# A change to a kernel

A Trainium2 kernel in raw Bass. Each change is traced through the code before it is run; then its result is given, and at the end why.

## The inputs

From the reference program:

~~~python
D_MODEL = 1024
BATCH = 1
SEQ = 1024
DEPTH = 1
CHUNK = 64
N_META = 16
HEAD_DIM = 64
SB_HEADS = 8
SWA_HEADS = 8
SWA_KV_HEADS = 2
SWA_GROUP = SWA_HEADS // SWA_KV_HEADS
SB_WIDTH = SB_HEADS * HEAD_DIM
SWA_WIDTH = SWA_HEADS * HEAD_DIM
SWA_KV_WIDTH = SWA_KV_HEADS * HEAD_DIM
MIX_WIDTH = SB_WIDTH + SWA_WIDTH
IN_WIDTH = 3 * SB_WIDTH + SWA_WIDTH + 2 * SWA_KV_WIDTH
IN_SPLITS = (SB_WIDTH, 2 * SB_WIDTH, 3 * SB_WIDTH, 3 * SB_WIDTH + SWA_WIDTH,
             3 * SB_WIDTH + SWA_WIDTH + SWA_KV_WIDTH)
SB_BLOCK = 128
WINDOW = 128
WINDOW_CHUNKS = WINDOW // CHUNK
ROPE_THETA = 10000.0
PEER_HEADS = 8
PEER_N_KEYS = 128
PEER_N_EXPERTS = PEER_N_KEYS * PEER_N_KEYS
PEER_KEY_DIM = 128
PEER_HALF = PEER_KEY_DIM // 2
PEER_TOPK = 16
PEER_TOKEN_BLOCK = 128
RMS_EPS = 1e-6
kernel_name = 'hybrid_stickbreak_swa_sink_peer_block'
_drawn_inputs = setup_inputs
def setup_inputs(seed: int = 0) -> dict:
    key = jax.random.key(seed)
    ks = jax.random.split(key, 16)
    f32 = jnp.float32
    nrm = lambda k, shape, s: jax.random.normal(k, shape, f32) * s
    return {
        'x': nrm(ks[0], (BATCH, SEQ, D_MODEL), 1.0),
        'meta_tokens': nrm(ks[1], (N_META, D_MODEL), 1.0),
        'ln_mix': 1.0 + nrm(ks[2], (DEPTH, D_MODEL), 0.02),
        'w_in': nrm(ks[3], (DEPTH, D_MODEL, IN_WIDTH), D_MODEL ** -0.5),
        'sb_out_norm': 1.0 + nrm(ks[4], (DEPTH, SB_WIDTH), 0.02),
        'swa_out_norm': 1.0 + nrm(ks[5], (DEPTH, SWA_WIDTH), 0.02),
        'sinks': nrm(ks[6], (DEPTH, SWA_HEADS), 0.5),
        'w_out': nrm(ks[7], (DEPTH, MIX_WIDTH, D_MODEL), MIX_WIDTH ** -0.5),
        'ln_ffn': 1.0 + nrm(ks[8], (DEPTH, D_MODEL), 0.02),
        'peer_query': nrm(ks[9], (DEPTH, D_MODEL, PEER_HEADS * PEER_KEY_DIM), D_MODEL ** -0.5),
        'peer_sub_keys': nrm(ks[10], (DEPTH, PEER_HEADS, 2, PEER_N_KEYS, PEER_HALF), PEER_HALF ** -0.5),
        'expert_u': nrm(ks[11], (DEPTH, PEER_N_EXPERTS, D_MODEL), D_MODEL ** -0.5),
        'expert_v': nrm(ks[12], (DEPTH, PEER_N_EXPERTS, D_MODEL), 0.1),
        'final_norm': 1.0 + nrm(ks[13], (D_MODEL,), 0.02),
    }
def setup_inputs(seed=0):
    import zlib
    import numpy as np
    out = dict(_drawn_inputs(seed))
    spreads = {}
    factors = {'sb_out_norm': 17.387,
     'swa_out_norm': 16.875,
     'sinks': 8.0,
     'ln_ffn': 30.244,
     'final_norm': 7.559}
    for name, (base, spread) in spreads.items():
        noise = np.random.default_rng([zlib.crc32(name.encode()), seed]).standard_normal(out[name].shape)
        drawn = base * np.exp(spread * noise) if base else spread * noise
        out[name] = __import__('jax').numpy.asarray(drawn.astype(out[name].dtype))
    for name, factor in factors.items():
        out[name] = (out[name] * factor).astype(out[name].dtype)
    return out
~~~

## The kernel

This version passes the check below. Parts that the changes do not touch are left out, as marked.

~~~python
from contextlib import ExitStack
import numpy as np
import concourse.bass as bass
from concourse import mybir
F32 = mybir.dt.float32
U32 = mybir.dt.uint32
ALU = mybir.AluOpType
ACT = mybir.ActivationFunctionType
AX = mybir.AxisListType
P = 128
D = 1024
SEQ = 1024
META = 16
HD = 64
HEADS = 8
PAIRS = HEADS // 2
DC = D // P
NT = SEQ // P
# ... lines 19 to 25 left out
EPS = 1e-6
# ... lines 27 to 29 left out
TOPK = 16
PH = 8
K = PH * TOPK
NEG = -1e30
NB = 9
GRP = 2
NG = K // GRP
# ... lines 37 to 48 left out
GW = 2 * P
# ... lines 50 to 61 left out
LATE_AT = {f: [28 + LATE_STEP[f][0] * u // LATE_STEP[f][1] for u in range(len(units))]
           for f, (g, units) in LATE.items()}
LOGS, SOFT, LATER = 2, 4, 4
# ... lines 65 to 84 left out
QA, KA, QB, VA, KV = range(5)
UNIT_KINDS = [(m, p) for p in range(PAIRS) for m in (QA, KA, VA)] + [(KV, 0), (KV, 1)] + [(QB, p) for p in range(PAIRS)]
FRONT_KINDS = [(QB, p) for p in range(PAIRS)] + [(KV, 0)] + [(m, p) for p in range(PAIRS) for m in (QA, KA)]
CHUNKS = ([(m, p, 0, 1) for m, p in FRONT_KINDS] + [(m, p, 1, 2) for m, p in UNIT_KINDS]
          + [(m, p, 2, 4) for m, p in UNIT_KINDS])
NF = len(FRONT_KINDS)
NU = len(UNIT_KINDS)
PIECES = [(m, p, tb, c) for c, (m, p, t0, t1) in enumerate(CHUNKS) for tb in range(t0, t1)]
NP = len(PIECES)
NH = NF + 3
SPARE = NF + 11
STB = 4
STAGED = [i for i, (m, p, tb, c) in enumerate(PIECES) if m == QB or tb]
# ... lines 98 to 100 left out
CHUNK_HOME = [c if c < NF else NF + ((c - NF) % 2 if c < SPARE else 1) for c in range(len(CHUNKS))]
NEXT_CHUNK = {c: next((a for a in range(max(c + 1, NF), len(CHUNKS)) if CHUNK_HOME[a] == CHUNK_HOME[c]), None)
              for c in range(NF, len(CHUNKS))}
# ... lines 104 to 113 stand in the diff
PIECE_BANK = [i % 2 for i in range(NF)] + [0, 1, 1] + [7] * (NP - NH)
PIECE_BEFORE = [max((j for j in range(i) if PIECE_BANK[j] == PIECE_BANK[i]), default=None) for i in range(NP)]
# ... lines 116 to 122 stand in the diff
    if _G == GRP * ONE_MORE:
        _free = [1] + _free
    if _G == GRP * NARROW:
        _free = [slot for slot in _free if slot not in (2, 3)]
    if _G == GRP * WIDE:
        _free = [2, 3] + _free
    SLOT.append(_free.pop(0))
# ... lines 130 to 136 stand in the diff
C_GAIN = C_WM + 2 * WIN
C_LNM = C_GAIN + 8
# ... lines 139 to 142 left out
class Own:
    def __init__(self, engine, semaphore):
        self.engine, self.semaphore, self.n = engine, semaphore, 0
    def link(self, instruction):
        self.n += 1
        instruction.then_inc(self.semaphore, 1)
        self.engine.wait_ge(self.semaphore, self.n)
    def settle(self):
        if self.n:
# ... lines 152 to 158 stand in the diff
        def sem(name):
            return ctx.enter_context(nc.semaphore(name))
        def scratch(name, shape):
            return nc.dram_tensor(name, shape, F32, kind="Internal").ap()
        def parts(region, sizes):
            at, views = 0, []
            for words in sizes:
                views.append(region[:, at:at + words])
                at += words
            return views
        def grid(view, a):
            return view.rearrange("p (a n) -> p a n", a=a)
        ps = ctx.enter_context(nc.psum_tensor("ps", [P, 8, 512], F32))
        cst = sb("cst", C_ALL)
        ident = cst[:, C_ID:C_ID + P]
        negtri = cst[:, C_TRI:C_TRI + P]
        negones = cst[:, C_ONES:C_ONES + P]
# ... lines 176 to 181 left out
        lnmix = cst[:, C_LNM:C_LNM + DC]
        ident64 = cst[:, C_ID64:C_ID64 + HALF]
        stage_v = sb("stage", D)
        oa_v = sb("oa", 2 * PAIRS * P)
# ... lines 186 to 199 stand in the diff
        wout = grid(r_wo[:, :], DC)
        r_wq = sb("r_wq", DC * D)
# ... lines 202 to 213 left out
        gid_v = sb("gid", 2 * P)
# ... lines 215 to 243 left out
        cs, ci = grid(cs_v, PH), grid(ci_v, PH)
# ... lines 245 to 254 left out
        lsp2_v, lw0_v = parts(qT_v, [512, 512])
        lsp3 = (lsp[:, 0, :, :], lsp[:, 1, :, :], grid(lsp2_v, 2))
# ... lines 257 to 263 stand in the diff
        stage = [stage_v[:, GW * u:GW * u + GW] for u in range(STB)]
        kb_first = r_wk[:, TOP_AT + 2 * 256 + 2 * PH * NC + 512 + 2 * K:TOP_AT + 2 * 256 + 2 * PH * NC + 512 + 4 * K]
# ... lines 266 to 280 left out
        epscol = small[:, 59:60]
        newton = small[:, 60:64]
# ... lines 283 to 298 stand in the diff
        stage_out = [sem(f"stage_out{i}") for i in range(STB)]
        proj_summed, proj_kept, turn_done, rope_done = (
            sem("proj_summed"), sem("proj_kept"), sem("turn_done"), sem("rope_done"))
        oa_first = sem("oa_first")
        kb_out, idx_half = sem("kb_out"), sem("idx_half")
        ob_kept, ob_summed, ob_scaled, ob_added = sem("ob_kept"), sem("ob_summed"), sem("ob_scaled"), sem("ob_added")
        q0_kept, key0_done, key0_kept, key0_read = sem("q0_kept"), sem("key0_done"), sem("key0_kept"), sem("key0_read")
        eps_set = sem("eps_set")
        lq_in, lkv_in = [sem(f"lq_in{i}") for i in range(2)], [sem(f"lkv_in{i}") for i in range(LKB)]
        lz_half, lz_ready, llog_ready, lsp_ready, ltri_done, lacc_ready, lw_ready, lw_used = (
            sem("lz_half"), sem("lz_ready"), sem("llog_ready"), sem("lsp_ready"), sem("ltri_done"),
            sem("lacc_ready"), sem("lw_ready"), sem("lw_used"))
        lo_ready = sem("lo_ready")
        wout_in, wq_in = sem("wout_in"), sem("wq_in")
        wout_scaled = sem("wout_scaled")
        tile_in, score_done, max_ready, exp_ready, p_ready = (
            sem("tile_in"), sem("score_done"), sem("max_ready"), sem("exp_ready"), sem("p_ready"))
        pt_done, pt_kept_a, pt_kept_v, ob_done, ob_ready, ssq_done, r2_ready = (
            sem("pt_done"), sem("pt_kept_a"), sem("pt_kept_v"), sem("ob_done"), sem("ob_ready"),
# ... lines 318 to 323 left out
        gate_in, gate_exp, routed = sem("gate_in"), sem("gate_exp"), sem("routed")
        rows_in = [sem(f"rows_in{i}") for i in range(NB)]
        idx_ready, dotted, diag_ready, rows_used = (
            sem("idx_ready"), sem("dotted"), sem("diag_ready"), sem("rows_used"))
        hs_in = sem("hs_in")
        gid_ready = sem("gid_ready")
        h2_copied, h2_free, h3_ready, h3_squared, out_ready, out_done = (
            sem("h2_copied"), sem("h2_free"), sem("h3_ready"), sem("h3_squared"), sem("out_ready"),
            sem("out_done"))
        passed = {}
        for name in ("pe", "act", "dve", "pool", "sp"):
            passed[name] = sem("passed_" + name)
        act_own, dve_own = sem("act_own"), sem("dve_own")
        def gate(eng, name, semaphore, value):
            eng.wait_ge(semaphore, value)
            eng.sem_inc(passed[name], 1)
        N_SIDE = 2
        block = ctx.enter_context(nc.Block())
# ... lines 342 to 362 stand in the diff
            e.dma_start(sinkb[:, :], sinks.partition_broadcast(P)).then_inc(side_in, 16)
            load_chunk(8)
            e.dma_start(grid(r_wq[:, 0:DC * VW], DC), w_v).then_inc(wv_in, 16)
            for c in range(9, NF + 2):
                load_chunk(c)
            e.dma_start(keysT[:, :, :], keys_t).then_inc(side_in, 16)
            e.dma_start(hs[:, :], x[0:P, :]).then_inc(hs_in, 16)
            e.sem_inc(h2_free, 1)
            def store_piece(i):
                m, p, tb, c = PIECES[i]
                t0 = GW * tb
                e.wait_ge(proj_kept, i + 1)
                if m == KA and tb == 0:
                    e.dma_start(lkv_dram[:, p, 0:2, 0:P], grid(k_first[:, p, 0:GW], 2)).then_inc(kf_out, 16)
                    e.dma_start(lkm_dram[:, p, :], k_first[:, p, GW:GW + META]).then_inc(kf_out, 16)
# ... lines 378 to 395 left out
            def stored(n):
                for m in range(STB):
                    e.wait_ge(stage_out[m], 16 * sum(i < n for i in STAGED[m::STB]))
            def load_window(t):
                t0 = P * t - CHUNK
                e.dma_start(qb_v, qb_dram[:, t, :, :].rearrange("p i n -> p (i n)")).then_inc(tile_in, 16)
                e.dma_start(kbcur[:, META:WIN], kb_dram[:, t0:t0 + 3 * CHUNK]).then_inc(tile_in, 16)
                e.dma_start(cs_of[:, :, META:WIN], rope_of[:, :, META + P * t:WIN + P * t]).then_inc(tile_in, 16)
                e.dma_start(vprev[META:PREV, :], vb_dram[t0:t0 + CHUNK, :]).then_inc(tile_in, 16)
# ... lines 405 to 407 left out
            for s in range(NS + 1):
                if s - 1 in PIECE_AT:
                    i = PIECE_AT[s - 1]
                    c = PIECES[i][3]
                    if c in NEXT_CHUNK:
                        e.wait_ge(proj_summed, i + 1)
# ... lines 414 to 421 stand in the diff
                if s == 13:
# ... lines 423 to 431 left out
                    for c in range(DC):
                        e.dma_start(wq[:, c, :], w_query[:, c, :]).then_inc(wq_in, 16)
# ... lines 434 to 450 left out
            def late_moves(b, first):
# ... lines 452 to 464 left out
                    load_queries(1)
# ... lines 466 to 471 stand in the diff
                    if u == 2:
                        if pairs == 2:
                            if b < STREAM_BLOCKS:
# ... lines 475 to 482 left out
                    else:
                        e.dma_start(grid(lkv[m][:, 0:META], 1), lkm_dram[:, pair_of(i), :]).then_inc(lkv_in[m], 16)
                        e.dma_start(grid(lkv[m][0:META, P:2 * P], 1), lvm_dram[:, pair_of(i), :]
                                    ).then_inc(lkv_in[m], 16)
# ... lines 487 to 495 stand in the diff
                    stored(pieces_by(NG * b + NG - 1))
# ... lines 497 to 524 left out
        def _(pool):
            g = nc.gpsimd
            g.memset(vprev[:, :], 0.0).then_inc(zeroed, 1)
            g.memset(kbcur[:, META:META + CHUNK], 0.0).then_inc(zeroed, 1)
# ... lines 529 to 539 left out
            def late_add(b, first, u):
                g_, units = LATE[first]
                i, j = units[u]
                if j < NT:
# ... lines 544 to 550 stand in the diff
            gate(pool, "pool", proj_summed, NF)
            gate(pool, "pool", lw_used, len(FIRST_UNITS))
            def add_group(b, late, u):
                at = NG * b + LATE_AT[late][u] + LATER + 4
                return LATE_AT[late][u] + LATER + (3 if NARROW <= at < WIDE else 4)
            def gathers_of(b, late=None):
                for k in range(K):
# ... lines 558 to 562 left out
                    G = K * b + k
                    if BEFORE[G] is not None:
# ... lines 565 to 574 stand in the diff
                                         ).then_inc(rows_in[SLOT[G]], 16)
                    if late is not None and k % GRP == GRP - 1:
# ... lines 577 to 582 left out
        def _(act):
            a = nc.scalar
            own = Own(act, act_own)
            link = own.link
            def log_exp_table():
                act.sem_inc(passed["act"], 1)
                a.preload_act_table_set("natural_log_exp_and_others")
            def rsqrt_of(r, sums, n):
                link(a.activation(r, sums, ACT.Ln, scale=1.0 / n, bias=epscol[0:r.shape[0], :]))
                return a.activation(r, r, ACT.Exp, scale=-0.5)
            def rsqrt_mean(r, sums, n):
                log_exp_table()
# ... lines 595 to 607 stand in the diff
                if k == 2:
# ... lines 609 to 611 left out
                    for p in range(PAIRS):
                        last = a.activation(vprev[0:META, FAR * p:FAR * p + FAR], ps[meta_rows(p), 6, P:P + FAR], ACT.Copy)
                    last.then_inc(v_kept, 1)
                else:
# ... lines 616 to 623 stand in the diff
                w = GW + META if m == KA and tb == 0 else GW
                sums = piece_sums(i, w)
                if tb == 0 and m in (QA, KA):
                    into = (q_first if m == QA else k_first)[:, p, :]
                elif tb == 0 and m == KV:
                    into = kb_first
                else:
                    s = STAGED.index(i)
                    into = stage[s % STB]
# ... lines 633 to 635 left out
                if m == QB and tb == 0:
                    a.activation(qb[:, p, :], sums[:, 0:P], ACT.Copy, scale=scale)
                    into, sums = into[:, 0:P], sums[:, P:GW]
# ... lines 639 to 679 left out
            def tile_step(step, t):
                if step == "exp":
                    act.wait_ge(max_ready, t + 1)
                    for h in range(HEADS):
                        a.activation(ssb[:, h, :], ssb[:, h, :], ACT.Exp, bias=nmx[:, h:h + 1],
                                     accum_out=rs[:, h:h + 1])
# ... lines 686 to 742 left out
                elif step[0] == "gexp":
                    h0, h1 = PARTS[t][step[1]]
                    act.wait_ge(gate_in, part_number(t, step[1]))
                    a.activation(gn[:, TOPK * h0:TOPK * h1], gn[:, TOPK * h0:TOPK * h1], ACT.Exp).then_inc(gate_exp, 1)
            at0 = {9: ["exp", ("V", 0)], 10: ["pT"], 11: [("V", 1)], 13: [("V", 2)], 14: ["ob"], 16: ["ob_r2"], 19: ["oa", "r2"],
                   20: ["h2sq"], 22: ["hnT"], 23: ["q0", "key0"], 24: [("gexp", 0)]}
# ... lines 749 to 756 stand in the diff
                    first_weights(2 * c - 1)
# ... lines 758 to 779 left out
            at = {5: "exp", 8: "pT", 10: "ob", 11: "oa", 13: "r2", 16: "h2sq", 19: "hnT", 24: ("qT", 0),
# ... lines 781 to 784 left out
            def finish(b):
# ... lines 786 to 791 left out
                rsqrt_of(r4[:, 1:2], r4[:, 0:1], D).then_inc(h3_squared, 1)
            def experts_of(b, more, late=None):
                for n in range(NG):
                    act.wait_ge(dotted, K * b + GRP * (n + 1))
                    link(a.activation(actv[:, GRP * n:GRP * n + GRP], actv[:, GRP * n:GRP * n + GRP], ACT.Gelu))
                    act.wait_ge(gid_ready, NG * b + n + 1)
                    for k in range(GRP * n, GRP * n + GRP):
                        a.activation(uv[:, SLOT[K * b + k], 0:HALF], gid[(NG * b + n) % 3][:, k % GRP, :], ACT.Copy,
                                     scale=actv[:, k:k + 1]).then_inc(diag_ready, 1)
# ... lines 801 to 804 left out
                    if more and n in (at if b else at_first):
# ... lines 806 to 811 stand in the diff
                            late_weights(b, late, u)
# ... lines 813 to 819 left out
        def _(dve):
            v = nc.vector
            own = Own(dve, dve_own)
            link = own.link
# ... lines 824 to 830 stand in the diff
                v.tensor_scalar(m, sums, 1.0 / n, EPS, ALU.mult, ALU.add)
                link(v.tensor_tensor(q, r, r, ALU.mult))
# ... lines 833 to 868 stand in the diff
                    link(i)
                    i = v.tensor_tensor(sp[:, :, c0:c0 + P], sp[:, :, c0:c0 + P],
                                        mask01.unsqueeze(1).to_broadcast([P, 2, P]), ALU.mult)
# ... lines 872 to 887 left out
            def late_softplus(b, first, u):
                g, units = LATE[first]
                r, c0, own_ = extent(g, units[u][1])
                sp = lsp3[u % 3][0:r, :, :]
# ... lines 892 to 952 left out
            def tile_step(step, t):
# ... lines 954 to 1028 left out
                elif step[0] in ("scores", "numbers"):
                    h0, h1 = PARTS[t][step[1]]
                    heads, second = slice(h0, h1), slice(PH + h0, PH + h1)
                    both, into = (topv, cs) if step[0] == "scores" else (topf, ci)
# ... lines 1033 to 1085 left out
            at = {2: "rope", 4: "mask", 6: "norm", 8: "pT", 14: "r2", 15: "h2", 17: "hn", 33: ("scores", 0), 34: ("numbers", 0),
# ... lines 1087 to 1149 left out
            def experts_of(b, more, late=None):
# ... lines 1151 to 1156 left out
                for n in range(NG + 1):
# ... lines 1158 to 1179 left out
                                late_out(b, late, i)
                    if more and n in (at if b else at_first):
# ... lines 1182 to 1187 stand in the diff
            add_rows(NT - 1)
            finish(NT - 1)
        @block.tensor
# ... lines 1191 to 1210 stand in the diff
                    pe.wait_ge(wv_in, 16)
# ... lines 1212 to 1224 left out
                last.then_inc(v_summed, 1)
            def sum_piece(i):
# ... lines 1227 to 1236 stand in the diff
                    gate(pe, "pe", proj_kept, PIECE_BEFORE[i] + 1)
                if i >= NH:
                    at = STREAM_GROUPS[i - NH]
# ... lines 1240 to 1248 left out
                if m == VA or (m, p) == (KV, 1):
                    for u in range(2):
                        for c in range(DC):
                            last = t_.matmul(piece_sums(i)[:, P * u:P * u + P], xnT[:, tb - 1, c, P * u:P * u + P],
                                             w[:, c, :], start=c == 0, stop=c == DC - 1)
# ... lines 1254 to 1259 stand in the diff
            def bank(u, r, c0, c1=GW, r0=0):
# ... lines 1261 to 1366 left out
            def spread_gain(at):
                for c in range(DC):
                    last = t_.matmul(ps[:, 4 + c // 4, P * (c % 4):P * (c % 4) + P], cst[:, at + c:at + c + 1].to_broadcast([P, P]),
                                     ident, start=True, stop=True)
                last.then_inc(gain_spread, 1)
            def tile_step(step, t):
# ... lines 1373 to 1376 left out
                elif step == "turn":
                    k0 = META if t else 0
                    if t == 0:
                        pe.wait_ge(zeroed, 2)
                        pe.wait_ge(proj_kept, 1 + PAIRS)
# ... lines 1382 to 1389 left out
                    t_.matmul(ps[:, 2 if t else 7, k0:WIN], perm, kbcur[:, k0:WIN], start=True, stop=True)
                    t_.matmul(ps[:, 6, :], perm, qb_v, start=True, stop=True).then_inc(turn_done, 1)
# ... lines 1392 to 1398 stand in the diff
                        for h in range(2):
# ... lines 1400 to 1437 left out
                elif step[0] == "mix":
# ... lines 1439 to 1441 left out
                    into = 2 + i
# ... lines 1443 to 1446 left out
                    if t == 0 and i == 2:
                        pe.wait_ge(ob_kept, 1)
                        into = 6
                    if t == 0 and i == 3:
                        pe.wait_ge(proj_kept, NF + 1)
                        into = 0
# ... lines 1453 to 1467 left out
                elif step[0] == "query":
# ... lines 1469 to 1472 left out
                    into = ps[:, 7, 0:P] if (t, h) == (0, 0) else ps[:, 4 + h // 4, P * (h % 4):P * (h % 4) + P]
# ... lines 1474 to 1499 left out
            at0 = {7: ["turn"], 8: ["scores"], 9: [("V", 0)], 10: ["pT"], 11: [("V", 1)], 13: [("V", 2)], 14: ["pv"],
                   15: ["ob_sum", ("mix", 2)], 16: [("mix", 3)], 18: [("mix", 0, 0, 2), ("mix", 1, 0, 2)],
# ... lines 1502 to 1511 stand in the diff
                    if 0 <= u < len(FIRST_UNITS):
# ... lines 1513 to 1519 left out
                if 0 <= c < len(FIRST_UNITS) // 2:
# ... lines 1521 to 1526 stand in the diff
                    if step[0] == "V":
                        sum_values(step[1])
                    else:
# ... lines 1530 to 1537 stand in the diff
            at[25].append(("keys", 0))
# ... lines 1539 to 1541 left out
            def experts_of(b, more, late=None):
                for n in range(NG):
# ... lines 1544 to 1550 left out
                    pe.wait_ge(diag_ready, K * b + GRP * n + GRP)
                    for i in range(2):
                        for j in range(GRP):
# ... lines 1554 to 1556 left out
                            if i == 1:
                                last.then_inc(rows_used, 1)
# ... lines 1559 to 1567 left out
                        spread_gain(C_FN)
# ... lines 1569 to 1574 stand in the diff
                        for u in late_units(late, n - WEIGHTS[late] - 1):
# ... lines 1576 to 1606 left out
def kernel(x, meta_tokens, ln_mix, w_in, sb_out_norm, swa_out_norm, sinks, w_out, ln_ffn, peer_query,
           peer_sub_keys, expert_u, expert_v, final_norm):
    from concourse import bacc
# ... lines 1610 to 1616 stand in the diff
    qb = qb[:, order]
    w_chunks = np.stack([rows(m[:, P * i:P * i + P]) for m in (qa, ka, qb, va) for i in range(PAIRS)] + [rows(kb), rows(vb)])
    w_out = np.concatenate([w_out[:width], w_out[width:][order]])
    gains = np.concatenate([np.asarray(sb_out_norm)[0], np.asarray(swa_out_norm)[0][order]])
    consts = constants()
    consts[:, C_GAIN:C_GAIN + 8] = gains.reshape(8, P).T
    consts[:, C_LNM:C_LNM + DC] = np.asarray(ln_mix)[0].reshape(DC, P).T
    consts[:, C_LNF:C_LNF + DC] = np.asarray(ln_ffn)[0].reshape(DC, P).T
# ... lines 1625 to 1631 stand in the diff
        ("experts", np.concatenate([np.asarray(expert_u)[0], np.asarray(expert_v)[0]], axis=1)),
# ... lines 1633 to 1642 left out
~~~

## The check

Each version is built for the chip and then run in the instruction-level simulator with its race detector on. The run must end, and the outputs must be finite and agree with the reference within bounds. A version can fail by a data race, a semaphore race, a deadlock, NaN or inf, wrong values, a read of memory that it has not written, or a refusal by the build. The simulator fills memory that was never written with NaN and refuses most reads of bytes that still belong to an earlier tile.

## Change 1, to the kernel above

~~~diff
--- before.py
+++ after.py
@@ -104,10 +104,13 @@
 FRONT_AT = list(range(13)) + [14, 17, 20]
 PIECE_AT = dict(zip(FRONT_AT, range(NH)))
 NS = 24
-STREAM_GROUPS = ([0, 1, 2, 4, 6, 7, 8, 9, 12, 20, 21, 23, 33, 35, 37]
+STREAM_GROUPS = ([0, 1, 2, 4, 6, 7, 8, 9, 12, 20, 22, 24, 33, 36, 39]
                  + [NG * b + n for b in (1, 2) for n in (0, 1, 4, 5, 8, 9, 17, 18, 21, 22, 25, 26, 33, 35, 43, 45, 51, 53)])
 STREAM_AT = {n: NH + k for k, n in enumerate(STREAM_GROUPS)}
 STREAM_BLOCKS = 3
+FAR_LOAD, FAR_ROOT, FAR_SCALE = 13, 58, (60, 61)
+FAR_SQUARES = {54: (0, 1, 2), 55: (3, 4), 56: (5, 6, 7)}
+FAR_SUMS = {n + 1: cs for n, cs in FAR_SQUARES.items()}
 SSQ_AT, KEYS_AT = (15, 12, 12), 29
 def pieces_by(n):
     return NH + sum(at <= n for at in STREAM_GROUPS)
@@ -116,7 +119,7 @@
 PARTS = [((0, 1), (1, 2), (2, 4), (4, 6), (6, 8))] + [((0, 4), (4, 8))] * (NT - 1)
 def part_number(t, i):
     return sum(len(parts) for parts in PARTS[:t]) + i + 1
-ONE_MORE, NARROW, WIDE = 43, 56, STREAM_BLOCKS * NG
+ONE_MORE, NARROW, WIDE = 43, 46, STREAM_BLOCKS * NG
 RING = [8, 7, 0, 4, 5, 6, 2, 3]
 SLOT, BEFORE, _free = [], [], list(RING)
 for _G in range(NT * K):
@@ -130,7 +133,6 @@
     _free.append(SLOT[-1])
     BEFORE.append(max((at for at in range(max(0, _G - NB), _G) if SLOT[at] == SLOT[_G]), default=None))
 VISIT = [SLOT[:G + 1].count(slot) for G, slot in enumerate(SLOT)]
-TILES = [0, 1, NT] + list(range(2, NT))
 C_ID, C_TRI, C_ONES, C_M01, C_MNEG, C_PERM = (P * i for i in range(6))
 C_IOTA = 6 * P
 C_WM = C_IOTA + NC
@@ -152,7 +154,7 @@
             self.engine.wait_ge(self.semaphore, self.n)
             self.engine.sem_clear(self.semaphore)
             self.n = 0
-def block_program(nc, x, meta, w_chunks, w_v, consts, rope_cs, w_out, sinks, w_query, keys_t, experts, out):
+def block_program(nc, x, first_columns, columns, w_chunks, w_v, consts, rope_cs, w_out, sinks, w_query, keys_t, experts, out):
     with ExitStack() as ctx:
         def sb(name, words):
             return ctx.enter_context(nc.sbuf_tensor(name, [P, words], F32))
@@ -186,14 +188,10 @@
         keysT = grid(sb("keysT", PH * NKEYS), PH)
         r_uv = sb("r_uv", NB * 2 * D)
         uv = grid(r_uv[:, :], NB)
-        xt_of = {}
-        xt_of[0], xt_of[1] = parts(r_uv, [D, D])
         xnT = r_uv[:, 2 * D:8 * D].rearrange("p (b c n) -> p b c n", b=SEQ // GW - 1, c=DC)
         xn0_v, vall_v, units_v, xt_v = parts(r_uv[:, 8 * D:], [DC * (GW + META), 3 * VW, 2 * D, 4 * D])
         xn0, vall = grid(xn0_v, DC), grid(vall_v, 3)
-        xt_of[2], xt_of[3], xt_of[4], xt_of[5] = parts(xt_v, [D, D, D, D])
-        xt_of[6], xt_of[7] = parts(units_v, [D, D])
-        xt_of[NT] = vall_v[:, 0:D]
+        sq_columns = (grid(xt_v[:, 0:DC * (GW + META)], DC), grid(r_uv[:, 0:DC * GW], DC))
         faz_v, fw_v = parts(units_v, [2 * GW * 2, 2 * GW * 2])
         faz, fw = grid(faz_v, 2), grid(fw_v, 2)
         r_wo = sb("r_wo", DC * D)
@@ -257,7 +255,12 @@
         lw = (grid(lw0_v, 2), grid(lw1_v, 2))
         cs_of = grid(lw1_v[:, 0:2 * WIN], 2)
         turned_q, turned_k = grid(ssb_v[:, 0:512], PAIRS), ssb_v[:, 512:512 + WIN]
-        nssq, nr = actv[:, 0:NT + 1], actv[:, NT + 1:2 * NT + 2]
+        near = [pT_v[:, 512 * u:512 * u + 512] for u in range(4)]
+        far = [pT_v[:, 0:512], pT_v[:, D:D + 512], stage_v[:, 0:512], stage_v[:, 512:D], ssb_v[:, 3 * 512:2048]]
+        sq_far = far + far[0:3]
+        r_columns = (near[0][:, 0:GW + META], near[1][:, 0:GW], far[3])
+        newton_columns = ((near[2], near[3]),) * 2 + ((far[4], far[0]),)
+        sq_next_sum = near[3][:, 0:GW]
         facc = ssb_v[:, 2 * 512:4 * 512].rearrange("p (u h n) -> p u h n", u=2, h=2)
         q_first, (k_first_v,) = grid(hnn, PAIRS), parts(r_wk[:, TOP_AT:], [PAIRS * (GW + META)])
         k_first = grid(k_first_v, PAIRS)
@@ -283,16 +286,17 @@
         qb_dram = scratch("qb_dram", [P, NT, PAIRS, P])
         kb_dram = scratch("kb_dram", [P, SEQ])
         vb_dram = scratch("vb_dram", [SEQ, P])
-        xs_dram = scratch("xs_dram", [P, 4 * D])
         lq_dram = scratch("lq_dram", [P, PAIRS, SEQ])
         lkv_dram = scratch("lkv_dram", [P, PAIRS, NT, 2 * P])
         lkm_dram = scratch("lkm_dram", [P, PAIRS, META])
         lvm_dram = scratch("lvm_dram", [META, PAIRS, P])
         consts_in, side_in, wv_in = sem("consts_in"), sem("side_in"), sem("wv_in")
         gain_spread = sem("gain_spread")
-        xs_out, xs_in = sem("xs_out"), sem("xs_in")
-        x_in = [sem(f"x_in{i}") for i in range(NT + 1)]
-        squared, scaled, turned, xT_ready = sem("squared"), sem("scaled"), sem("turned"), sem("xT_ready")
+        ones_set, xs_in = sem("ones_set"), sem("xs_in")
+        x_in = [sem(f"x_in{i}") for i in range(DC // 2 + 1)]
+        squared, col_summed, xT_ready = sem("squared"), sem("col_summed"), sem("xT_ready")
+        logged, rooted, next_reduced = sem("logged"), sem("rooted"), sem("next_reduced")
+        far_squared, far_summed = sem("far_squared"), sem("far_summed")
         v_summed, v_kept, zeroed = sem("v_summed"), sem("v_kept"), sem("zeroed")
         side_out, v_out, kf_out = sem("side_out"), sem("v_out"), sem("kf_out")
         chunk_in = [sem(f"chunk_in{i}") for i in range(NF + 2)]
@@ -342,21 +346,18 @@
         @block.sync
         def _(sp_eng):
             e = sp_eng
-            def load_x(n):
-                rows = x[n * P:n * P + P, :] if n < NT else meta
-                e.dma_start(xt_of[n][0:rows.shape[0], :], rows).then_inc(x_in[n], 16)
             def load_chunk(c):
                 m, p, t0, t1 = CHUNKS[c]
                 e.dma_start(chunk_home(c), w_chunks[PAIRS * m + p]).then_inc(chunk_in[CHUNK_HOME[c]], 16)
             rope_of = rope_cs.rearrange("p (a n) -> p a n", a=2)
-            load_x(0)
+            for h in range(DC // 2):
+                e.dma_start(xn0[:, 2 * h:2 * h + 2, :], first_columns[:, 2 * h:2 * h + 2, :]).then_inc(x_in[h], 16)
+            load_chunk(0)
             e.dma_start(cst[:, :], consts).then_inc(consts_in, 16)
-            load_x(1)
-            load_chunk(0)
-            load_x(NT)
             for c in range(1, 7):
                 load_chunk(c)
-                load_x(c + 1)
+                if c == 2:
+                    e.dma_start(xnT[:, 0, :, :], columns[:, 0, :, :]).then_inc(x_in[DC // 2], 16)
                 if c == 4:
                     e.dma_start(cs_of[:, :, :], rope_of[:, :, 0:WIN]).then_inc(tile_in, 16)
             load_chunk(7)
@@ -414,8 +415,6 @@
                         load_chunk(NEXT_CHUNK[c])
                     store_piece(i)
                 if s == 9:
-                    e.wait_ge(xT_ready, len(TILES))
-                    e.dma_start(xs_dram, r_uv[:, 4 * D:8 * D]).then_inc(xs_out, 16)
                     e.wait_ge(proj_summed, 8)
                     for c in (4, 5, 6, 7, 0, 1, 2, 3):
                         e.dma_start(wout[:, c, :], w_out[:, c, :]).then_inc(wout_in, 16)
@@ -466,6 +465,9 @@
                 at = NG * b + (11 if b else 16)
                 for u, (i, j) in enumerate(units):
                     m = u % LKB
+                    if (b, u) == (0, FAR_LOAD):
+                        gate(e, "sp", rows_used, NB + max(G for G in range(K) if SLOT[G] in (2, 3)) + 1)
+                        e.dma_start(xnT[:, 1:3, :, :], columns[:, 1:3, :, :]).then_inc(xs_in, 16)
                     if u >= 2:
                         piece_moves(at, NG * b + load_group(first, u))
                         at = NG * b + load_group(first, u)
@@ -487,9 +489,6 @@
                     for p in range(pairs - 2):
                         if u == last_of(first, p) + LKB:
                             load_queries(p + 2)
-                if b == 0:
-                    gate(e, "sp", rows_used, NB + max(G for G in range(K) if SLOT[G] in (2, 3)) + 1)
-                    e.dma_start(r_uv[:, 4 * D:8 * D], xs_dram).then_inc(xs_in, 16)
                 piece_moves(at, NG * b + NG)
                 gate(e, "sp", lw_used, ub + len(units))
                 if b < STREAM_BLOCKS:
@@ -544,7 +543,7 @@
                     r, c0, own = extent(g_, j)
                     gate(pool, "pool", ltri_done, unit_base(b, first) + u + 1)
                     add_to(lacc, lsp3[u % 3], c0, own).then_inc(lacc_ready, 1)
-            gate(pool, "pool", turned, NT + 1)
+            gate(pool, "pool", col_summed, 2)
             gate(pool, "pool", side_out, 16 * 2)
             gate(pool, "pool", v_out, 16 * 2 * PAIRS)
             gate(pool, "pool", v_summed, 3)
@@ -565,10 +564,7 @@
                         pool.wait_ge(rows_used, NB + BEFORE[G] + 1)
                     elif SLOT[G] == 1:
                         gate(pool, "pool", proj_summed, NF + NU)
-                    elif G < K:
-                        if SLOT[G] == 2:
-                            gate(pool, "pool", xs_out, 16)
-                    elif SLOT[G] in (2, 3):
+                    elif G >= K and SLOT[G] in (2, 3):
                         gate(pool, "pool", proj_summed, NP)
                     g.indirect_dma_start(uv[:, SLOT[G], :], None, experts,
                                          bass.IndirectOffsetOnAxis(idx[b % 2][:, k:k + 1], 0)
@@ -595,13 +591,36 @@
                 return rsqrt_of(r, sums, n)
             act.wait_ge(eps_set, 1)
             log_exp_table()
-            def square_rows(k):
-                n = TILES[k]
-                rows = P if n < NT else META
-                act.wait_ge(x_in[n], 16)
-                link(a.activation(pT_v[0:rows, D * (k % 2):D * (k % 2) + D], xt_of[n][0:rows, :], ACT.Square,
-                                  accum_out=nssq[0:rows, k:k + 1]))
-                rsqrt_of(nr[0:rows, k:k + 1], nssq[0:rows, k:k + 1], D).then_inc(squared, 1)
+            def square_first(h):
+                act.wait_ge(x_in[h], 16)
+                a.activation(sq_columns[0][:, 2 * h:2 * h + 2, :], xn0[:, 2 * h:2 * h + 2, :], ACT.Square).then_inc(squared, 1)
+            def square_next():
+                act.wait_ge(x_in[DC // 2], 16)
+                for h in range(2):
+                    a.activation(sq_columns[1][:, 4 * h:4 * h + 4, :], xnT[:, 0, 4 * h:4 * h + 4, :], ACT.Square
+                                 ).then_inc(squared, 1)
+            def root_columns(tb):
+                if tb < 2:
+                    act.wait_ge(col_summed, tb + 1)
+                else:
+                    act.wait_ge(far_summed, DC)
+                sums, n = ((ps[:, 2, 0:GW + META], D), (ps[:, 3, 0:GW], D), (ps[:, 7, :], -D))[tb]
+                r = r_columns[tb]
+                a.activation(r, sums, ACT.Ln, scale=1.0 / n, bias=epscol).then_inc(logged, 1)
+                act.wait_ge(logged, tb + 1)
+                a.activation(r, r, ACT.Exp, scale=-0.5).then_inc(rooted, 1)
+            def square_far(c):
+                if c == 0:
+                    act.wait_ge(xs_in, 16)
+                if c == 2:
+                    for m in range(STB):
+                        gate(act, "act", stage_out[m], 16 * sum(i < pieces_by(NG - 1) for i in STAGED[m::STB]))
+                if c >= 5:
+                    gate(act, "act", far_summed, c - 4)
+                a.activation(grid(sq_far[c], 2), xnT[:, 1:3, c, :], ACT.Square).then_inc(far_squared, 1)
+            def root_far():
+                log_exp_table()
+                root_columns(2)
             def keep_values(k):
                 n, rows = ((0, P), (1, P), (2, META))[k]
                 act.wait_ge(v_summed, k + 1)
@@ -616,8 +635,9 @@
                     a.activation(vall[0:rows, n, 0:512], ps[0:rows, 7, :], ACT.Copy)
                     own_values = (vown[:, :], vall[:, 1, 512:VW])[k]
                     a.activation(own_values, ps[0:rows, 6, 0:P], ACT.Copy).then_inc(v_kept, 1)
-            for k in range(5):
-                square_rows(k)
+            for h in range(DC // 2):
+                square_first(h)
+            root_columns(0)
             def keep_piece(i):
                 m, p, tb, c = PIECES[i]
                 scale = QSCALE if m in (QA, QB) else 1.0
@@ -749,8 +769,10 @@
             for s in range(NS + 1):
                 if s - 1 in PIECE_AT:
                     keep_piece(PIECE_AT[s - 1])
-                if s + 5 < len(TILES):
-                    square_rows(s + 5)
+                if s == 2:
+                    square_next()
+                if s == 4:
+                    root_columns(1)
                 c = s - FIRST_AT
                 if 1 <= c <= len(FIRST_UNITS) // 2:
                     first_weights(2 * c - 2)
@@ -806,6 +828,11 @@
                         tile_step((at if b else at_first)[n], b + 1)
                     if n in (own_at if b else own_first):
                         tile_step((own_at if b else own_first)[n], b)
+                    if b == 0:
+                        for h in FAR_SQUARES.get(n, ()):
+                            square_far(h)
+                        if n == FAR_ROOT:
+                            root_far()
                     if late is not None and (late_units(late, n - WEIGHTS[late]) or late_units(late, n - LOGS)):
                         log_exp_table()
                         for u in late_units(late, n - WEIGHTS[late]):
@@ -824,7 +851,7 @@
             dve.sem_inc(h3_ready, 1)
             v.memset(onecol, 1.0)
             v.memset(epscol, EPS).then_inc(eps_set, 1)
-            dve.wait_ge(consts_in, 16)
+            v.memset(gid_v[:, 0:P], 1.0).then_inc(ones_set, 1)
             def polish(r, sums, n):
                 rows, w = r.shape
                 m, q = (newton[0:rows, w * i:w * i + w] for i in range(2))
@@ -833,36 +860,31 @@
                 link(v.tensor_tensor(q, q, m, ALU.mult))
                 link(v.tensor_scalar(q, q, -0.5, 1.5, ALU.mult, ALU.add))
                 link(v.tensor_tensor(r, r, q, ALU.mult))
-            def norm_rows(k):
-                n = TILES[k]
-                rows = P if n < NT else META
-                dve.wait_ge(squared, k + 1)
-                polish(nr[0:rows, k:k + 1], nssq[0:rows, k:k + 1], D)
-                v.tensor_scalar(xt_of[n][0:rows, :], xt_of[n][0:rows, :], nr[0:rows, k:k + 1], None, ALU.mult
-                                ).then_inc(scaled, 1)
-            def keep_turned(k):
-                n = TILES[k]
-                rows = P if n < NT else META
-                if n < 2 or n == NT:
-                    at = P * n if n < NT else GW
-                    into = xn0[:, :, at:at + rows]
-                else:
-                    into = xnT[:, n // 2 - 1, :, P * (n % 2):P * (n % 2) + P]
-                dve.wait_ge(turned, k + 1)
-                for c in range(0, DC, 4):
-                    last = v.tensor_tensor(
-                        into[:, c:c + 4, :], grid(ps[:, 2 + 2 * (k % 2) + c // 4, :], 4)[:, :, 0:rows],
-                        lnmix[:, c:c + 4].unsqueeze(2).to_broadcast([P, 4, rows]), ALU.mult)
-                last.then_inc(xT_ready, 1)
-            norm_rows(0)
-            norm_rows(1)
-            keep_turned(0)
-            keep_turned(1)
-            norm_rows(2)
-            for k in range(3, len(TILES)):
-                norm_rows(k)
-                keep_turned(k - 1)
-            keep_turned(len(TILES) - 1)
+            def polish_columns(tb, sums, n):
+                r, (m, q) = r_columns[tb], newton_columns[tb]
+                m, q = m[:, 0:r.shape[1]], q[:, 0:r.shape[1]]
+                dve.wait_ge(logged, tb + 1)
+                v.tensor_scalar(m, sums, 1.0 / n, EPS, ALU.mult, ALU.add)
+                dve.wait_ge(rooted, tb + 1)
+                link(v.tensor_tensor(q, r, r, ALU.mult))
+                link(v.tensor_tensor(q, q, m, ALU.mult))
+                link(v.tensor_scalar(q, q, -0.5, 1.5, ALU.mult, ALU.add))
+                link(v.tensor_tensor(r, r, q, ALU.mult))
+            def scale_columns(columns, r):
+                for c in range(DC):
+                    last = v.scalar_tensor_tensor(out=columns[:, c, :], in0=columns[:, c, :], scalar=lnmix[:, c:c + 1], in1=r,
+                                                  op0=ALU.mult, op1=ALU.mult)
+                    if columns is xn0:
+                        last.then_inc(xT_ready, 1)
+                if columns is not xn0:
+                    last.then_inc(xT_ready, 1)
+            polish_columns(0, ps[:, 2, 0:GW + META], D)
+            dve.wait_ge(consts_in, 16)
+            scale_columns(xn0, r_columns[0])
+            dve.wait_ge(squared, DC // 2 + 2)
+            v.tensor_reduce(sq_next_sum, sq_columns[1].rearrange("p c n -> p n c"), AX.X, ALU.add).then_inc(next_reduced, 1)
+            polish_columns(1, ps[:, 3, 0:GW], D)
+            scale_columns(xnT[:, 0, :, :], r_columns[1])
             def softplus(u, sp, az, z, c0, own_):
                 i = v.scalar_tensor_tensor(out=sp[:, :, c0:GW], in0=z, scalar=0.0, in1=az, op0=ALU.max, op1=ALU.add)
                 if own_:
@@ -1182,6 +1204,11 @@
                         tile_step((at if b else at_first)[n], b + 1)
                     for step in (at_own if b else own_first).get(n, ()):
                         tile_step(step, b)
+                    if b == 0 and n in FAR_SCALE:
+                        h = FAR_SCALE.index(n)
+                        if h == 0:
+                            polish_columns(2, ps[:, 7, :], -D)
+                        scale_columns(xnT[:, 1 + h, :, :], r_columns[2][:, GW * h:GW * h + GW])
             own.settle()
             for b in range(NT):
                 experts_of(b, b < NT - 1, LATE_OF[b] if b < len(LATE_OF) else None)
@@ -1191,20 +1218,24 @@
         def _(pe):
             t_ = nc.tensor
             pe.sem_inc(rows_used, NB)
-            pe.wait_ge(consts_in, 16)
+            ones = gid_v[:, 0:P]
             def idle_products(n):
                 for _ in range(n):
-                    t_.matmul(ps[:, 7, 0:P], ident, ident, start=True, stop=True)
-            def turn_rows(k):
-                n = TILES[k]
-                rows = P if n < NT else META
-                if k >= 2:
-                    pe.wait_ge(xT_ready, k - 1)
-                pe.wait_ge(scaled, k + 1)
+                    t_.matmul(ps[:, 7, 0:P], ones, ones, start=True, stop=True)
+            def sum_first():
                 for c in range(DC):
-                    last = t_.transpose(ps[:, 2 + 2 * (k % 2) + c // 4, P * (c % 4):P * (c % 4) + rows],
-                                        xt_of[n][0:rows, P * c:P * c + P], ident[0:rows, 0:rows])
-                last.then_inc(turned, 1)
+                    if c % 2 == 0:
+                        pe.wait_ge(squared, c // 2 + 1)
+                    last = t_.matmul(ps[:, 2, 0:GW + META], ones, sq_columns[0][:, c, :], start=c == 0, stop=c == DC - 1)
+                last.then_inc(col_summed, 1)
+            def sum_next():
+                pe.wait_ge(next_reduced, 1)
+                t_.matmul(ps[:, 3, 0:GW], ones, sq_next_sum, start=True, stop=True).then_inc(col_summed, 1)
+            def sum_far(c):
+                if c == 0:
+                    gate(pe, "pe", proj_kept, pieces_by(NG - 1))
+                gate(pe, "pe", far_squared, c + 1)
+                t_.matmul(ps[:, 7, :], negones, sq_far[c], start=c == 0, stop=c == DC - 1).then_inc(far_summed, 1)
             def sum_values(k):
                 at, rows = ((0, P), (P, P), (GW, META))[k]
                 if k == 0:
@@ -1227,10 +1258,10 @@
                 m, p, tb, c = PIECES[i]
                 if CHUNK_START[c] == i:
                     gate(pe, "pe", chunk_in[CHUNK_HOME[c]], 16 * chunk_loads(c))
-                if i in (0, 4, NF):
-                    gate(pe, "pe", xT_ready, {0: 2, 4: 3, NF: 5}[i])
-                if i == NF + NU:
-                    gate(pe, "pe", xs_in, 16)
+                if i == NF:
+                    gate(pe, "pe", xT_ready, DC + 1)
+                if i in (NF + NU, NF + NU + 1):
+                    gate(pe, "pe", xT_ready, DC + 2 + i - NF - NU)
                 if i == NF + 1:
                     gate(pe, "pe", ob_added, 1)
                 if PIECE_BEFORE[i] is not None:
@@ -1254,6 +1285,8 @@
                 else:
                     width = GW + META if tb == 0 and m in (KA, KV) else GW
                     for c in range(DC):
+                        if i == 0:
+                            pe.wait_ge(xT_ready, c + 1)
                         tokens = xnT[:, tb - 1, c, :] if tb else xn0[:, c, 0:width]
                         last = t_.matmul(piece_sums(i, width), w[:, c, :], tokens, start=c == 0, stop=c == DC - 1)
                 last.then_inc(proj_summed, 1)
@@ -1392,7 +1425,7 @@
                 elif step == "scores":
                     pe.wait_ge(rope_done, t + 1)
                     if t == 0:
-                        pe.wait_ge(xT_ready, len(TILES))
+                        pe.wait_ge(xT_ready, DC + 1)
                     elif t > 1:
                         pe.wait_ge(out_ready, t - 1)
                     for c in range(4):
@@ -1502,10 +1535,10 @@
                    19: ["ssq", ("mix", 0, 2, 4), ("mix", 1, 2, 4)], 20: ["gain"], 22: ["hnT"],
                    23: [("query", 0), ("query", 1, 0, 2), "key0", ("query", 1, 2, DC), ("query", 2), ("query", 3), ("query", 4), ("keys", 0)],
                    24: [("query", h) for h in range(5, PH)] + [("keys", 1)]}
-            idle_products(11)
-            for k in range(2):
-                turn_rows(k)
-            idle_products(6)
+            pe.wait_ge(ones_set, 1)
+            idle_products(12)
+            sum_first()
+            idle_products(12)
             for s in range(NS + 1):
                 c = s - FIRST_AT
                 for u in (2 * c - 4, 2 * c - 3):
@@ -1521,6 +1554,8 @@
                     for opens in (True, False):
                         first_scores(2 * c, 0 if opens else 1, opens)
                         first_scores(2 * c + 1, 1 if opens else 0, opens)
+                if s == 7:
+                    pe.wait_ge(consts_in, 16)
                 if s == 8:
                     pe.wait_ge(side_in, 16 * N_SIDE)
                 for step in at0.get(s, ()):
@@ -1530,8 +1565,8 @@
                         tile_step(step, 0)
                 if s in PIECE_AT:
                     sum_piece(PIECE_AT[s])
-                if s + 2 < len(TILES):
-                    turn_rows(s + 2)
+                if s == 2:
+                    sum_next()
             at = {1: ["turn"], 3: ["scores"], 7: ["pT"], 9: ["pv"], 10: [("mix", 0)], 11: [("mix", 1)], 12: ["ssq", ("mix", 2)],
                   13: [("mix", 3)], 16: ["gain"], 18: ["hnT"], 29: [("keys", 1)]}
             at.update({20 + h: [("query", h)] for h in range(PH)})
@@ -1569,6 +1604,9 @@
                     if more:
                         for step in (at if b else at_first).get(n, ()):
                             tile_step(step, b + 1)
+                    if b == 0:
+                        for h in FAR_SUMS.get(n, ()):
+                            sum_far(h)
                     if late is not None:
                         for u in late_units(late, n - LATER):
                             late_later(b, late, u)
@@ -1610,7 +1648,7 @@
     from concourse.bass_utils import run_bass_kernel_spmd
     def rows(w):
         return w.reshape(-1, P, w.shape[-1]).transpose(1, 0, 2)
-    w_in, w_out = np.asarray(w_in)[0], np.asarray(w_out)[0]
+    x, w_in, w_out = np.asarray(x)[0], np.asarray(w_in)[0], np.asarray(w_out)[0]
     width = HEADS * HD
     order = np.arange(width).reshape(2, PAIRS, HD).transpose(1, 0, 2).reshape(-1)
     qa, ka, va, qb, kb, vb = np.split(w_in, [width, 2 * width, 3 * width, 4 * width, 4 * width + P], axis=1)
@@ -1625,7 +1663,8 @@
     consts[:, C_FN:C_FN + DC] = np.asarray(final_norm).reshape(DC, P).T
     keys_t = np.asarray(peer_sub_keys)[0].transpose(1, 3, 0, 2).reshape(P, PH, NKEYS)
     given = [
-        ("x", np.asarray(x)[0]), ("meta", np.asarray(meta_tokens)), ("w_chunks", w_chunks),
+        ("x", x), ("first_columns", rows(np.concatenate([x[0:GW], np.asarray(meta_tokens)]).T)),
+        ("columns", rows(x[GW:].T).reshape(P, DC, -1, GW).transpose(0, 2, 1, 3)), ("w_chunks", w_chunks),
         ("w_v", rows(np.concatenate([m[:, w * i:w * i + w] for i in range(PAIRS) for m, w in ((va, P), (vb, FAR))], axis=1))), ("consts", consts),
         ("rope_cs", rope_table()), ("w_out", rows(w_out)), ("sinks", np.asarray(sinks)[0]),
         ("w_query", rows(np.asarray(peer_query)[0])), ("keys_t", keys_t),
~~~

### Trace

1. Hunks in order.
- STREAM_GROUPS entries move (20,21,23,33,35,37 become 20,22,24,33,36,39); FAR_* tables added; NARROW 56 becomes 46; TILES removed.
- `block_program` takes `first_columns, columns` in place of `meta`. xt_of, nssq, nr are removed; sq_columns (xt_v, r_uv head), near, far, r_columns, newton_columns, sq_next_sum (pT_v, stage_v, ssb_v) are added.
- xs_dram and xs_out go; ones_set, col_summed, logged, rooted, next_reduced, far_* appear; x_in has 5 entries.
- SP: column loads, FAR_LOAD at unit 13 of block 0. Pool: gates col_summed 2; the xs_out gate is dropped.
- ACT: squares and roots. DVE: polish and scale. PE: ones products into banks 2, 3, 7; turn_rows gone.
- Host: columns are built transposed.

2. Shapes. xn0 is [P, 8, 272]; `rows(concat.T)`: (1024, 272) becomes (128, 8, 272). `first_columns[:, 2h:2h+2, :]` matches. `columns`: x[256:].T is (1024, 768); rows gives (128, 8, 768), reshape (128, 8, 3, 256), transpose (128, 3, 8, 256). xnT is b=3, c=8, n=256. They match. x stays in the inputs for the residual.

3. Region map in words. r_uv holds 9*2048 = 18432. xnT takes 2048..8*1024 = 8192, 6144 words = 3*8*256. xt_v is 4096 words; xn0 2176, vall 3*VW, units 2048, xt 4096 make the 10240 remainder, so VW = 640. sq_columns[0] needs 8*272 = 2176 of xt_v; sq_columns[1] needs 2048 at r_uv[0:2048], slot 0. xnT block 0 is slot 1; blocks 1 and 2 are slots 2 and 3. All fit.

4. First squares. ACT waits x_in[h] at 16, writes sq_columns[0], increments squared 1..4. PE waits squared c//2+1 for c even: 1,2,3,4. The matmul is 272 wide in bank 2, start at c=0. ACT completes in order on its strict queue. The lhsT is ones, so every partition holds the sum over 1024 features. col_summed=1.
`ones` is gid_v[:, 0:P], memset by DVE, ones_set 1, waited by PE. Who overwrites gid_v? The expert phase writes it, on a left-out line; PE's ones reads finish by sum_next at s=2, long before routing of tile 0. A chain of waits from sum_next to the routing exists through the values: DVE polish(1) needs logged 2, which needs col_summed 2. Closed. idle_products only run in the start.

5. root_columns(0). ACT waits col_summed 1, Ln from bank 2 to near[0][:, 0:272], logged 1; waits; Exp, rooted 1. DVE: waits logged 1, writes m = near[2][:, 0:272] reading bank 2; waits rooted 1; q = r*r in near[3], then the chain with link.
Is m written before its consumer on DVE without a link? `v.tensor_scalar(m...)` has no link, followed by `link(v.tensor_tensor(q, r, r))`. That reads r, not m; then the next op reads m. The linked wait is on own semaphore value of the later DVE op; DVE is a strict FIFO, so the completion of q implies m's. The same unlinked shape stands in the old polish, whose first line also was an unlinked m followed by a linked q. Closes on in-order completion.
DVE and ACT both touch bank 2: ACT's Ln is finished (logged) when DVE reads. ACT does not read it again. Fine.

6. epscol for ACT: eps_set awaited. `bias=epscol` with 128 partitions. For tb=2, scale = 1/(-1024) times bank 7 sums made with negones. Is negones -1 throughout? Its name and use say so; the constants are unprinted, but negative sums times negative scale give the mean.

7. scale_columns(xn0): scalar_tensor_tensor in place, in0 xn0 slice, scalar lnmix column, in1 near[0]; all SBUF, partitions 0. consts_in awaited by DVE first. The last polish write is linked. ACT's squares read xn0; DVE writes after col_summed, which follows squared 4. Ordered transitively via logged. Each c increments xT_ready: 1..8. PE piece 0 waits c+1; other front pieces rely on PE's earlier waits, piece 0 being first. Piece 4's old gate 3 vanishes: meta columns 256..271 are part of xn0, covered by 8. sum_values reads xn0 also, after piece 0 unless placed earlier; its lines are left out, step at s=9 or so.

8. Next block. ACT square_next runs at s=2 after keep_piece(1) : squared 5 and 6. DVE waits DC//2+2 = 6, reduces sq_columns[1] over c to near[3][:, 0:256]. near[3] was q for tb 0: same engine, and earlier readers were linked. next_reduced 1; PE at s=2, sum_next into bank 3, after sum_piece(2). Is there a cycle? DVE needs ACT square_next, which needs keep_piece(0), keep_piece(1) (proj_summed 1, 2), PE pieces 0, 1 done before sum_next. No cycle. ACT root_columns(1) at s=4 waits col_summed 2. DVE polish(1): logged 2. r = near[1], m = near[2], q = near[3]; PE's read of near[3] precedes col_summed 2, then logged 2, then rooted 2, then q. Closed. xT_ready increments to 9 = DC+1, matching `i == NF` and the scores gate.
Bank 3 and bank 2 versus pieces: PIECE_BANK for front is i % 2 or 0,1,1, so 0 and 1. First-unit scores begin with s = FIRST_AT later; first_scores' banks are on left-out lines. Readers of banks 2 and 3 here: ACT's Ln and DVE's m reads. PE writing bank 2 or 3 afterwards needs an order with DVE's polish(1) read; DVE issues polish(1) before any softplus, so a unit whose output PE reuses is protected only if awaited. The old code had PE wait xT_ready len(TILES) only at scores as well, and transposes in banks 2 to 5 up to s=6, so first units cannot use those banks early without a gate. Their printed absence leaves some risk.

9. The sq_columns[1] in slot 0 and xnT block 0 in slot 1. Pool gathers into slot order RING 8,7,0,...: slot 0 is third, after col_summed 2 (implying the reduce and squares are done) and proj_summed NF, lw_used. sq_columns[0] lies in xt_v, words 14336..16512, slots 7 and 8; PE's reads finished at col_summed 1. Closed. units_v faz/fw in 12288..14336 (slot 6): gated by lw_used.
Slots 2 and 3 were holding xnT blocks 1,2, formerly saved through xs_out; now they are not loaded until FAR_LOAD, so no gate is needed. Nothing writes them early. Who reads xnT 1, 2 early? After FAR_LOAD the far squares and scales, then the CHUNKS (m,p,2,4) pieces, gated later.

10. FAR_LOAD. SP at block 0, unit 13 waits rows_used NB + last G < 128 with SLOT in (2,3) + 1. NARROW is 46 : from G = 92 slots 2 and 3 leave the free list. The condition runs `if _G == 92: _free = [without 2, 3]`; but a slot is appended to _free after use. Which are still off the list at G=92? SLOT.append pops first, then at the bottom `_free.append(SLOT[-1])` of the same G, so every slot is on the list at the top; the left-out lines do not break this reading. So after 92 none is 2 or 3 until WIDE 384. Last G in (2,3) is at most 91, so group 45; rows_used reaches it when PE does group 45. SP unit 13 of block 0: late-unit step LATE_AT = 28 + ratio*u. SP stalls there until group 45; moves u>=2 of later units need SP's loads. Does unit u=13's or later unit's load have to arrive before PE group 45? LATE_AT[13] unseen because LATE_STEP is left out; unit loads run LKB ahead at most, and the query for u=13 must be present by group LATE_AT[13].

11. Correctness of that ordering: is a deadlock possible? If 28 + step*13 <= 45 with steps >= 1.3, LATE_AT[13] >= 45. If block 0 has 18 units at a ratio near 1.5, u=13 lies near 47. The author's choice of NARROW 46 alongside u = 13 fits that; the values are not printed. The load at u=13 itself waits for lw_used of an older unit, and PE's late chain reads it later. Also rows_used for G<=91 does not wait on unit 13 when its first PE use comes at group 46 or later.

12. Pool stream: pieces of STREAM_GROUPS 0..14 are NU - ... count 15; UNIT_KINDS has 12+2+4 = 18; NF = 13, NH = 16, so pieces 13..15 are front and 15 more make 31 = NF+NU. So all tb=1 pieces complete at group 39. ONE_MORE 43 gates slot 1 with proj_summed NF+NU at G = 86: group 39 precedes group 43. But Pool prefetches about 9 ahead: PE at 39 does not need slot-1 rows of G=86. Closed. pieces_by(63) = 16+15 = 31.

13. Far squares. ACT at n=54: c=0 waits xs_in 16, into far[0] = pT_v[:, 0:512]; c=1 pT_v[1024:1536]; c=2 stage_v[0:512] after stage_out waits, the values for STAGED i<31; c=3 stage_v[512:1024]; c=4 ssb_v[1536:2048]; c=5..7 reuse far[0..2] gated far_summed 1..3. PE sum_far at n = 55 (0,1,2), 56 (3,4), 57 (5,6,7). Squares at 56 need far_summed 1..3, produced at PE 55: PE's loop at 55 comes after its diag_ready wait for group 55, which ACT issues in its n=55. Then ACT at n=56 waits for PE at 55. No cycle. bank 7: PE gates proj_kept 31, so the last piece's ACT copy is done. Stage is still being stored by SP: stage_out 16*count; SP stores through piece_moves before its unit position. SP must not be stuck; FAR_LOAD precedes.

14. pT_v and ssb_v use at groups 54 to 61 of block 0. Tile 1's steps in ACT `at_first`: pT and ob, run early, before 54; tile 1's pT goes to hnn and sq, not to pT_v, and is consumed by PE "pv", awaited on the way. turned_q/turned_k use ssb_v[0:...], facc ssb_v[1024:2048], first units only. far[4] is ssb_v[1536:2048]: ssb for tile 1 used at mask, exp, norm and PE's pT, before 54, then these words overwritten at tile 2's mask in block 1. DVE writes newton in far[4], far[0] at n=60 after logged 3 and rooted 3, after far_summed 8. Do late units use pT_v or ssb_v as lsp/lacc? lsp2 and lw0 are in qT_v; other views are left out. r_columns[2] = far[3] = stage_v[512:1024] is stages 2, 3; Ln at n=58 after far_summed 8, so PE's read of far[3] is over.

15. r at stage 2 and 3 must survive to DVE n=61 while stage pieces do not resume: the next stream piece is group 64, kept by ACT at or after group 64. Is ACT's keep_piece(31+) ordered after DVE's scale at 61? PIECE 31 = NF+NU gates xT_ready DC+2 = 10, piece 32 gates 11. Stage slot of STAGED index: staged counts through piece 30; front staged are 4 QB; VA and others tb=1 all staged, 18, so 22 staged in 0..30, next index 22 is stage 2, which is r's first half! Piece 31 gates xT_ready 10 only, the first half scale done at n=60; DVE's second scale at n=61 reads r_columns[2][:, 256:512] = stage_v[768:1024], stage 3. The stage 2 half is r[:, 0:256], read by the first scale, complete at 10. Piece 32 goes to stage 3, gated by 11. Both halves fit exactly.

16. Is tb of piece 31 2 and piece 32 3? Pieces (m,p,2,4) give tb=2 then 3: xnT[:, 1] and [:, 2]. Matches DC+2, DC+3. Later pieces inherit PE's waits. xT_ready is 8+1+1+1 = 11. DVE's experts loop at n=60 waits logged 3 from ACT n=58; ACT n=58 needs dotted for 58 groups, already given by DVE. No cycle. Slots 2, 3 return at G=384, gated proj_summed NP.

17. Other checks: bank 7 at 57..61. keep steps at ACT group 57 and on; tile 1 queries/keys run at PE 24 to 29; late units' banks are left out. tile 2 turn at block 1 uses 2 and 6. PE piece 31 writes bank 7 at group 64: PIECE_BEFORE gate is proj_kept of 30, and DVE's read of bank 7 at n=60 precedes xT_ready 10. Closed. Table sets: Ln and Exp after log_exp_table; ACT's Square is filler, and Gelu reload is left to the existing pattern.

18. Race-detector view of ones: `passed` gates are sem_incs and harmless. squared 5, 6 and rooted, logged have single incrementers. PE's first products before consts_in: piece 0 uses chunk_in, not consts; gates at s=7 precede "turn" and the first units' negtri; first_scores starts by its own step from FIRST_AT, whose value is not printed. If first units' triangular products ran before s=7 they would rely on DVE's consts wait, ordered through their softplus anyway.

19. Weighing. Every printed chain closes: stage halves against xT_ready 10 and 11, slots 2 and 3 against rows_used, bank 7 against proj_kept. Remaining risk lies in SP's stall at unit 13 against unprinted LATE_STEP, and in unprinted users of pT_v, ssb_v and banks 2, 3. The riskiest new access is r_columns[2] in the stages, closed by `pe.wait_ge`-style gate `xT_ready, DC + 2 + i - NF - NU`. The forecast is a pass.

Verdict before the run: it passes the check (chance of passing: 72 in 100).

### Result

The version passed the check. It also gave the right result on a Trainium2 chip.

## Why change 1 passed

A near version failed with a data race:

~~~text
PsumBankConflict: PSUM bank conflict (core 0): Activation READ(ps) and the earlier DVE READ(ps) both use PSUM bank 2, partitions 0-31, and nothing orders them: the earlier instruction is DVE instruction #4 and engine Activation is only synchronized with DVE instructions through #3.
Prior Instruction I-10437 : DVE TensorScalarPtr wait:S[col_summed]>=1 out=[dt.float32@r_wk_set+1024:[[12192, 128], [1, 272]]] in=[dt.float32@ps_set+1024:[[4096, 128], [1, 272]], 0.0009765625, 0.000001] op0=AluOpType.mult reverse0=False op1=AluOpType.add reverse1=False apply_transpose=False is_tensor_scalar_addr=False is_scalar_tensor_tensor=False is_tensor_tensor_scan=False negate_second_output=False 
[cut]
~~~

From that version to this one (the hunks that bear on the fault; 9 others are left out):

~~~diff
--- before.py
+++ after.py
@@ -290,5 +295,6 @@
         ones_set, xs_in = sem("ones_set"), sem("xs_in")
         x_in = [sem(f"x_in{i}") for i in range(DC // 2 + 1)]
-        squared, col_summed, rooted, xT_ready = sem("squared"), sem("col_summed"), sem("rooted"), sem("xT_ready")
+        squared, col_summed, xT_ready = sem("squared"), sem("col_summed"), sem("xT_ready")
+        logged, rooted, next_reduced = sem("logged"), sem("rooted"), sem("next_reduced")
         far_squared, far_summed = sem("far_squared"), sem("far_summed")
         v_summed, v_kept, zeroed = sem("v_summed"), sem("v_kept"), sem("zeroed")
@@ -595,21 +601,25 @@
                                  ).then_inc(squared, 1)
             def root_columns(tb):
-                act.wait_ge(col_summed, tb + 1)
-                w = GW if tb else GW + META
-                rsqrt_of(r_columns[tb], ps[:, 2 + tb, 0:w], D).then_inc(rooted, 1)
-            def square_far(h):
-                if h == 0:
+                if tb < 2:
+                    act.wait_ge(col_summed, tb + 1)
+                else:
+                    act.wait_ge(far_summed, DC)
+                sums, n = ((ps[:, 2, 0:GW + META], D), (ps[:, 3, 0:GW], D), (ps[:, 7, :], -D))[tb]
+                r = r_columns[tb]
+                a.activation(r, sums, ACT.Ln, scale=1.0 / n, bias=epscol).then_inc(logged, 1)
+                act.wait_ge(logged, tb + 1)
+                a.activation(r, r, ACT.Exp, scale=-0.5).then_inc(rooted, 1)
+            def square_far(c):
+                if c == 0:
                     act.wait_ge(xs_in, 16)
-                if h == 2:
+                if c == 2:
                     for m in range(STB):
                         gate(act, "act", stage_out[m], 16 * sum(i < pieces_by(NG - 1) for i in STAGED[m::STB]))
-                if h == 3:
-                    gate(act, "act", far_summed, 1)
-                a.activation(sq_far[h].rearrange("p c (b n) -> p b c n", b=2), xnT[:, 1:3, 2 * h:2 * h + 2, :], ACT.Square
-                             ).then_inc(far_squared, 1)
+                if c >= 5:
+                    gate(act, "act", far_summed, c - 4)
+                a.activation(grid(sq_far[c], 2), xnT[:, 1:3, c, :], ACT.Square).then_inc(far_squared, 1)
             def root_far():
                 log_exp_table()
-                act.wait_ge(far_summed, 3)
-                rsqrt_of(r_columns[2], ps[:, 7, :], -D).then_inc(rooted, 1)
+                root_columns(2)
             def keep_values(k):
                 n, rows = ((0, P), (1, P), (2, META))[k]
@@ -854,8 +864,5 @@
                 r, (m, q) = r_columns[tb], newton_columns[tb]
                 m, q = m[:, 0:r.shape[1]], q[:, 0:r.shape[1]]
-                if tb < 2:
-                    dve.wait_ge(col_summed, tb + 1)
-                else:
-                    dve.wait_ge(far_summed, 3)
+                dve.wait_ge(logged, tb + 1)
                 v.tensor_scalar(m, sums, 1.0 / n, EPS, ALU.mult, ALU.add)
                 dve.wait_ge(rooted, tb + 1)
~~~

The easiest place to break was the start, where two engines read one PSUM sum. ACT takes `Ln` of `ps[:, 2, 0:GW + META]`, and DVE's `polish_columns` reads the same words to form `m`. The deciding rule is in the message and in the Trainium skill's PSUM page: two engines on one bank and quadrant must be ordered, reads against reads included.

In the near version both engines waited only for PE: ACT `act.wait_ge(col_summed, tb + 1)`, DVE `dve.wait_ge(col_summed, tb + 1)`. The message names that pair: a DVE TensorScalarPtr with `S[col_summed]>=1`, and an Activation read of bank 2. Here `Ln` carries `.then_inc(logged, 1)`, which fires on completion, and DVE has `dve.wait_ge(logged, tb + 1)`, so DVE reads after ACT. ACT's `Exp` works on `r` in SBUF and does not touch the bank again.

The same pair of lines covers bank 3 and bank 7, whose near forms also shared one wait; the run stopped at bank 2, so those two are not run. In the kernel before the change ACT squared SBUF rows and, in the printed startup code, only DVE read the turned data in banks 2 to 5.

The trace in hindsight. The forecast was right. Step 5 decided it, with "ACT's Ln is finished (logged) when DVE reads"; steps 8 and 14 carry the order to banks 3 and 7. Step 19 ranked another access riskiest, which the near run does not support.

At least three numbers are false. The first is in step 16: "needs dotted for 58 groups". At n=58, `GRP * (n + 1)` is 118, which is 59 groups; no cycle follows. Step 10 has SP stall "until group 45"; by the printed slot list the last gather into slots 2 and 3 before `NARROW` is G = 88, which is group 44. Step 11 says that steps of at least 1.3 give `LATE_AT[13] >= 45`; at 1.3 the floored formula gives 28 + 16 = 44.

Steps 10 and 11 rested on the unprinted LATE_STEP, steps 14 and 17 on `at_first` and unprinted buffer and bank users, and step 18 on FIRST_AT. The result settles the doubts about SP's stall and the early users of banks 2 and 3 for this build only.

To carry over. When a change makes two engines read one PSUM sum, check that one engine's read waits on the other's completion; a shared wait on PE's product leaves the reads unordered.
